# A change to a kernel

A Trainium2 kernel in Tile for eight cores. Each change is traced through the code before it is run; then its result is given, and at the end why.

## The inputs

From the reference program:

~~~python
D_MODEL = 1024
BATCH = 1
SEQ = 512
DEPTH = 1
SSD_EXPAND = 2
D_INNER = SSD_EXPAND * D_MODEL
SSD_HEAD_DIM = 64
SSD_HEADS = D_INNER // SSD_HEAD_DIM
SSD_GROUPS = 8
SSD_STATE = 128
SSD_CONV = 5
SSD_CHUNK = 128
CONV_DIM = D_INNER + 2 * SSD_GROUPS * SSD_STATE
ATTN_HEAD_DIM = 64
ATTN_Q_HEADS = D_MODEL // ATTN_HEAD_DIM
ATTN_KV_HEADS = 4
ATTN_WIDTH = ATTN_Q_HEADS * ATTN_HEAD_DIM
KV_WIDTH = ATTN_KV_HEADS * ATTN_HEAD_DIM
WINDOW = 128
BLOCK = 128
N_BUCKETS = 32
MAX_DISTANCE = 128
D_FF = 4 * D_MODEL
EPS = 1e-6
IN_SPLITS = (D_INNER, CONV_DIM, 2 * SSD_HEADS, ATTN_WIDTH, KV_WIDTH, KV_WIDTH, 2 * D_MODEL)
N_IN = sum(IN_SPLITS)
kernel_name = 'hybrid_ssd_swa_encoder'
_drawn_inputs = setup_float32
def setup_float32(seed: int = 0) -> dict:
    key = jax.random.key(0)
    ks = jax.random.split(key, 24)
    f32 = jnp.float32
    nrm = lambda k, shape, s: jax.random.normal(k, shape, f32) * s
    gain = lambda k, shape: 1.0 + 0.05 * jax.random.normal(k, shape, f32)
    dt0 = jnp.exp(jax.random.uniform(ks[10], (DEPTH, 2, SSD_HEADS), f32, math.log(1e-3), math.log(1e-1)))
    return {
        'x': jax.random.normal(ks[0], (BATCH, SEQ, D_MODEL), f32),
        'pre_mix_norm': gain(ks[1], (DEPTH, D_MODEL)),
        'w_in': nrm(ks[2], (DEPTH, D_MODEL, N_IN), D_MODEL ** -0.5),
        'b_gate': nrm(ks[3], (DEPTH, 2 * D_MODEL), 0.1),
        'conv_w': nrm(ks[4], (DEPTH, SSD_CONV, 1, CONV_DIM), SSD_CONV ** -0.5),
        'conv_b': nrm(ks[5], (DEPTH, CONV_DIM), 0.02),
        'dt_bias': dt0 + jnp.log(-jnp.expm1(-dt0)),
        'a_log': jnp.log(jax.random.uniform(ks[6], (DEPTH, 2, SSD_HEADS), f32, 1.0, 16.0)),
        'd_skip': gain(ks[7], (DEPTH, SSD_HEADS)),
        'ssd_norm': gain(ks[8], (DEPTH, D_INNER)),
        'w_ssd_out': nrm(ks[9], (DEPTH, D_INNER, D_MODEL), D_INNER ** -0.5),
        'attn_sink': nrm(ks[11], (DEPTH, ATTN_Q_HEADS), 0.5),
        'rel_bias_table': nrm(ks[12], (N_BUCKETS, ATTN_Q_HEADS), 0.5),
        'w_attn_out': nrm(ks[13], (DEPTH, ATTN_WIDTH, D_MODEL), ATTN_WIDTH ** -0.5),
        'w_o': nrm(ks[14], (DEPTH, D_MODEL, D_MODEL), D_MODEL ** -0.5),
        'post_mix_norm': gain(ks[15], (DEPTH, D_MODEL)),
        'pre_mlp_norm': gain(ks[16], (DEPTH, D_MODEL)),
        'w_mlp_in': nrm(ks[17], (DEPTH, D_MODEL, D_FF), D_MODEL ** -0.5),
        'w_mlp_out': nrm(ks[18], (DEPTH, D_FF, D_MODEL), D_FF ** -0.5),
        'post_mlp_norm': gain(ks[19], (DEPTH, D_MODEL)),
    }
def setup_float32(seed=0):
    import zlib
    import numpy as np
    out = dict(_drawn_inputs(seed))
    spreads = {}
    factors = {'d_skip': 3.011, 'attn_sink': 8.0, 'conv_b': 2.76}
    for name, (base, spread) in spreads.items():
        noise = np.random.default_rng([zlib.crc32(name.encode()), seed]).standard_normal(out[name].shape)
        drawn = base * np.exp(spread * noise) if base else spread * noise
        out[name] = __import__('jax').numpy.asarray(drawn.astype(out[name].dtype))
    for name, factor in factors.items():
        out[name] = (out[name] * factor).astype(out[name].dtype)
    return out
def setup_inputs():
    return {k: jnp.asarray(v).astype(jnp.bfloat16) for k, v in setup_float32(0).items()}
~~~

## The kernel

This version passes the check below.

~~~python
from concourse import mybir
import concourse.bass as bass
import numpy as np
import ml_dtypes
BF = mybir.dt.bfloat16
F32 = mybir.dt.float32
OP = mybir.AluOpType
AF = mybir.ActivationFunctionType
AX = mybir.AxisListType
ALL = ("core_a", "core_b", "hbm")
NEG = -1e30
EPS = 1e-6
W_X, W_B, W_C, W_DT, W_Q, W_K, W_V, W_G = 2048, 4096, 5120, 6144, 6208, 7232, 7488, 7744
BUCKET_START = [0, 1, 2, 3, 4, 5, 6, 7, 8, 12, 16, 23, 32, 46, 64, 91]
def input_shard_spec():
    return {
        "ssd_norm": (None, ALL),
        "w_ssd_out": (None, ALL, None),
        "d_skip": (None, ALL),
        "rel_bias_table": (None, ALL),
        "attn_sink": (None, ALL),
        "dt_bias": (None, None, ALL),
        "a_log": (None, None, ALL),
    }
def _constants():
    i = np.arange(128)
    ident = np.eye(128)
    upper = (i[:, None] <= i[None, :]).astype(np.float64)
    lower = (i[:, None] >= i[None, :]).astype(np.float64)
    mask_f = np.where(i[None, :] >= i[:, None], 0.0, NEG)
    mask_b = np.where(i[None, :] <= i[:, None], 0.0, NEG)
    ones = np.ones((128, 128))
    sel = np.zeros((128, 8, 128))
    for dh in range(8):
        sel[dh, dh, :] = 1.0
        sel[8 + dh, dh, :] = 1.0
    ind = np.zeros((8, 4, 128))
    for hl in range(2):
        for c in range(4):
            ind[hl * 4 + c, c, :] = 1.0
    hot = np.zeros((128, 512))
    for m in range(511):
        rel = m - 255
        n = abs(rel)
        if n > 128:
            hot[32, m] = NEG
        else:
            b = max(k for k in range(16) if BUCKET_START[k] <= n)
            hot[b + (16 if rel > 0 else 0), m] = 1.0
    bf = lambda a: np.ascontiguousarray(a).astype(ml_dtypes.bfloat16)
    return (bf(np.concatenate([ident, upper, lower, mask_f, mask_b], 1)), bf(sel[0:16].reshape(16, -1)),
            bf(ind.reshape(8, -1)), bf(hot[0:33]))
def kernel(tc, ins, outs):
    nc = tc.nc
    V, S, G, T = nc.vector, nc.scalar, nc.gpsimd, nc.tensor
    GROUP = [list(range(8))]
    pid = nc.partition_id()
    cdram, sdram, idram, hdram = (nc.inline_tensor(c, name="const%d" % i) for i, c in enumerate(_constants()))
    x = ins["x"][0]
    w_in = ins["w_in"][0].rearrange("(k p) c -> p k c", p=128)
    with tc.sbuf_pool(name="sb", bufs=1) as sb, \
            tc.sbuf_pool(name="wk", bufs=2) as wk, \
            tc.psum_pool(name="pm", bufs=3) as pm, \
            tc.psum_pool(name="pt", bufs=2) as pt, \
            tc.psum_pool(name="pa", bufs=3) as pa, \
            tc.tile_pool(name="dr", bufs=1, space=bass.MemoryType.DRAM) as dr:
        def mm(shape=(128, 512), dt=F32):
            return pm.tile(list(shape), dt, name="mm")
        def tp(shape):
            t_ = pt.tile([128, 1024], BF, name="tp")
            n = int(np.prod(shape[1:]))
            v = t_[0:shape[0], 0:n]
            return v if len(shape) == 2 else v.rearrange("p (a b) -> p a b", a=shape[1])
        def at():
            return pa.tile([128, 512], F32, name="at")
        zt = sb.tile([1, 128], BF, name="zt")
        G.memset(zt[:], 0.0)
        mark = sb.tile([1, 8], F32, name="mark")
        eps = sb.tile([128, 1], F32, name="eps")
        V.memset(eps[:], EPS)
        sched = tc.manual_schedule(engines={mybir.EngineType.Activation, mybir.EngineType.PE})
        sched.__enter__()
        warm = sb.tile([128, 512], BF, name="warm", tag="sq")
        V.memset(warm[:], 0.0)
        wps = at()
        for i in range(8):
            T.matmul(wps[:], warm[:, 0:128], warm[:], start=True, stop=True)
        xh = sb.tile([128, 2, 4, 1024], BF, name="xh", tag="a16")
        xt = xh[:, 0]
        for t in range(4):
            nc.sync.dma_start(out=xt[:, t, :], in_=x[t * 128:(t + 1) * 128, :])
        cst = sb.tile([128, 640], BF, name="cst")
        S.dma_start(out=cst[:, 0:128], in_=cdram[:, 0:128])
        S.preload_act_table_set("natural_log_exp_and_others")
        ident, upper, lower, mask_f, mask_b = (cst[:, 128 * n:128 * n + 128] for n in range(5))
        def rows(ap, k):
            return ap.rearrange("(k p) -> k p", k=k)
        g1r = sb.tile([8, 128], BF, name="g1r")
        S.dma_start(out=g1r[:], in_=rows(ins["pre_mix_norm"][0], 8))
        tab = sb.tile([64, 2], BF, name="tab")
        G.memset(tab[32:33, :], 1.0)
        S.dma_start(out=tab[0:32, :], in_=ins["rel_bias_table"][:, :])
        hot = sb.tile([33, 512], BF, name="hot")
        S.dma_start(out=hot[:], in_=hdram[:, :])
        small = sb.tile([128, 16], BF, name="small")
        m8 = sb.tile([128, 4, 8, 128], BF, name="m8", tag="m8")
        sel0, selb, wq = m8[:, 0], m8[:, 1], m8[:, 2]
        wkk = m8[:, 3].rearrange("p k (a f) -> p k a f", a=2)
        csr = sb.tile([128, 512], BF, name="csr", tag="csr")
        for t_ in (csr, sel0, selb):
            V.memset(t_[:] if t_ is csr else t_, 0.0)
        prow = sb.tile([32, 128], BF, name="prow")
        G.memset(prow[:], 0.0)
        cw = ins["conv_w"][0, :, 0, :]
        cb = ins["conv_b"][0]
        ch_off = [pid * 256, pid * 256 + 128, pid * 128 + 2048, pid * 128 + 3072]
        for t in range(4):
            G.dma_start(out=prow[5 * t:5 * t + 5, :], in_=cw[:, bass.ds(ch_off[t], 128)])
        G.dma_start(out=prow[20:22, :], in_=rows(cb[bass.ds(pid * 256, 256)], 2))
        G.dma_start(out=prow[22:24, :], in_=cb[2048:4096].rearrange("(h c) -> h c", h=2)[:, bass.ds(pid * 128, 128)])
        G.dma_start(out=prow[24:26, :], in_=rows(ins["ssd_norm"][0], 2))
        G.dma_start(out=prow[26:28, :], in_=rows(ins["b_gate"][0][bass.ds(pid * 256, 256)], 2))
        dsk = sb.tile([128, 4], BF, name="dsk")
        G.dma_start(out=dsk[:], in_=ins["d_skip"][0:1, :].broadcast_to([128, 4]))
        snk = sb.tile([128, 2], BF, name="snk")
        G.dma_start(out=snk[:], in_=ins["attn_sink"][0:1, :].broadcast_to([128, 2]))
        xo = sb.tile([128, 512], BF, name="xo")
        for b in range(2):
            G.dma_start(out=xo[64 * b:64 * b + 64, :], in_=x[bass.ds(pid * 64, 64), 512 * b:512 * b + 512])
        prow2 = sb.tile([8, 128], BF, name="prow2")
        G.dma_start(out=prow2[:], in_=rows(ins["pre_mlp_norm"][0], 8))
        wxz = sb.tile([128, 8, 512], BF, name="wxz", tag="wxz")
        wgb = sb.tile([128, 8, 512], BF, name="wgb", tag="wgb")
        wvd = sb.tile([128, 8, 72], BF, name="wvd")
        kvh = pid // 2
        def wload(out, col, n):
            nc.sync.dma_start(out=out, in_=w_in[:, :, bass.ds(col, n)])
        for d in range(2):
            wload(wvd[:, :, 64 + 4 * d:68 + 4 * d], pid * 4 + (W_DT + 32 * d), 4)
        wload(wvd[:, :, 0:64], kvh * 64 + W_V, 64)
        nc.sync.dma_start(out=small[:, 0:8].rearrange("p (d r) -> p d r", d=2), in_=ins["dt_bias"][0].unsqueeze(0).broadcast_to([128, 2, 4]))
        nc.sync.dma_start(out=small[:, 8:16].rearrange("p (d r) -> p d r", d=2), in_=ins["a_log"][0].unsqueeze(0).broadcast_to([128, 2, 4]))
        wload(wgb[:, :, 0:128], pid * 128 + W_B, 128)
        nc.sync.dma_start(out=cst[:, 128:], in_=cdram[:, 128:])
        wload(wgb[:, :, 128:256], pid * 128 + W_C, 128)
        for t_ in (sel0, selb):
            nc.sync.dma_start(out=t_[0:16].rearrange("p a b -> p (a b)"), in_=sdram[:, :])
        nc.sync.dma_start(out=csr[32:40, :], in_=idram[:, :])
        wload(wxz[:, :, 0:256], pid * 256 + W_X, 256)
        wload(wq, pid * 128 + W_Q, 128)
        wload(wkk[:, :, 0, :], kvh * 64 + W_K, 64)
        tabb = sb.tile([64, 2, 128], BF, name="tabb")
        V.tensor_copy(tabb[0:33], tab[0:33, :].unsqueeze(2).broadcast_to([33, 2, 128]))
        scr = dr.tile([2, 128, 512], BF, name="scr")
        vec = sb.tile([128, 2, 512], BF, name="vec", tag="v2")
        bias = sb.tile([128, 2, 386], BF, name="bias")
        def bulk(out, name, k0, c0=0, c1=1024):
            k = out.shape[1]
            return nc.sync.dma_start(out=out, in_=ins[name][0].rearrange("(k p) c -> p k c", p=128)[:, k0:k0 + k, c0:c1])
        def behind(inst, *after):
            for a_ in after:
                tc.add_manual_dep(inst.ins, a_.ins.name, mybir.DependencyInfo(mybir.DependencyClass.Sync, mybir.DependencyReason.DATA), reason="load after exchange")
        def behind_all(insts, after):
            for i_ in insts:
                behind(i_, after)
        w1_home = ["w1a", "w1e", "ws0", "ws1", "ws2", "ws3", "m8", "cv"]
        w2_home = ["wxz", "hT", "wgb", "ecs", "wa0", "wa1", ("ex0", "ex1"), ("ey0", "ey1")]
        w1, w2 = [], []
        def load_w1(i, k0=0, k1=8):
            if k0 == 0:
                w1.append(sb.tile([128, 8, 512], BF, name="w1_%d" % i, tag=w1_home[i]))
            return bulk(w1[i][:, k0:k1, :], "w_mlp_in", k0, 512 * i, 512 * i + 512)
        def load_w2(i):
            tags = w2_home[i] if type(w2_home[i]) is tuple else (w2_home[i],)
            n, loads = 4 // len(tags), []
            for m, tag in enumerate(tags):
                w = sb.tile([128, n, 1024], BF, name="w2_%d_%d" % (i, m), tag=tag)
                loads.append(bulk(w[:], "w_mlp_out", 4 * i + n * m))
                w2.extend(w[:, k, :] for k in range(n))
            return loads
        ones = sb.tile([128, 3, 128], BF, name="ones")
        for n, val in enumerate((1.0, 1.0 / 256, 1.0 / 1024)):
            G.memset(ones[:, n], val)
        ones1, ones256, ones1024 = (ones[:, n] for n in range(3))
        ss = sb.tile([128, 4], F32, name="ss")
        rs = sb.tile([128, 4], F32, name="rs")
        lnv = sb.tile([128, 4], F32, name="lnv")
        hT = sb.tile([128, 8, 512], BF, name="hT", tag="hT")
        g1f = sb.tile([128, 8], F32, name="g1f")
        junk = sb.tile([128, 2, 1024], BF, name="junk", tag="z4")
        with tc.high_priority(), tc.manual_schedule(engines={mybir.EngineType.DVE}):
            bank = lambda: pa.tile([128, 4, 256], BF, name="at")
            hp = [[mm((128, 4, 256), BF), mm((128, 4, 256), BF)], [mm((128, 4, 256), BF), bank()]]
            def evac(k, h, on_act):
                src, dst, g = hp[h][k // 4][:, k % 4, :], hT[:, k, 256 * h:256 * h + 256], g1f[:, k:k + 1]
                if on_act:
                    S.activation(dst, src, AF.Copy, scale=g)
                else:
                    V.tensor_scalar(out=dst, in0=src, scalar1=g, scalar2=None, op0=OP.mult)
            def square(t):
                if t % 2 == 0:
                    S.activation(junk[:, 0], xt[:, t, :], AF.Square, accum_out=ss[:, t:t + 1])
                else:
                    V.scalar_tensor_tensor(out=junk[:, 1], in0=xt[:, t, :], scalar=1.0, in1=xt[:, t, :],
                                           op0=OP.mult, op1=OP.mult, accum_out=ss[:, t:t + 1])
            def scale(t):
                S.activation(lnv[:, t:t + 1], ss[:, t:t + 1], AF.Ln, bias=eps[:], scale=1.0 / 1024)
                S.activation(rs[:, t:t + 1], lnv[:, t:t + 1], AF.Exp, scale=-0.5)
                V.tensor_scalar(out=xh[:, 1, t], in0=xt[:, t, :], scalar1=rs[:, t:t + 1], scalar2=None, op0=OP.mult)
            def turn(t, dummies=0):
                for k in range(8):
                    T.transpose(hp[t // 2][k // 4][:, k % 4, (t % 2) * 128:(t % 2) * 128 + 128], xh[:, 1, t, k * 128:(k + 1) * 128], ident)
                for _ in range(dummies):
                    T.matmul(wps[:], warm[:, 0:128], warm[:], start=True, stop=True)
            gps = tp([128, 8])
            T.transpose(gps, g1r[:], ident[0:8, 0:8])
            square(0)
            square(1)
            V.tensor_copy(g1f[:], gps)
            scale(0)
            scale(1)
            square(2)
            square(3)
            turn(0)
            turn(1)
            scale(2)
            turn(2, 2)
            scale(3)
            turn(3, 2)
            for k in range(8):
                evac(k, 0, k in (0, 2, 4, 6, 7))
            for k in range(8):
                evac(k, 1, k in (2, 6))
        class Proj:
            def __init__(self, lhs, done):
                self.lhs, self.done, self.k = lhs, done, 0
            def run(self, n=8):
                if self.k == 0:
                    self.ps = mm()
                for _ in range(n):
                    k = self.k
                    T.matmul(self.ps[:], self.lhs(k), hT[:, k, :], start=k == 0, stop=k == 7)
                    self.k += 1
                if self.k == 8:
                    self.done(self.ps)
        vps = mm((128, 4, 128))
        for t in range(4):
            for k in range(8):
                T.matmul(vps[:, t, 0:72], hT[:, k, t * 128:(t + 1) * 128], wvd[:, k, :], start=k == 0, stop=k == 7)
        vt = sb.tile([128, 4, 64], BF, name="vt")
        S.copy(vt[:], vps[:, :, 0:64])
        cvb = sb.tile([128, 4, 516 + 640], BF, name="cvb", tag="cv")
        dg = cvb[:, :, 516:].rearrange("p t (k c) -> p t k c", k=5)
        ucv = cvb[:, :, 0:516]
        G.memset(ucv[:, :, 0:2], 0.0)
        G.memset(ucv[:, :, 514:516], 0.0)
        conv_lhs = [lambda k: wxz[:, k, 0:128], lambda k: wxz[:, k, 128:256], lambda k: wgb[:, k, 0:128], lambda k: wgb[:, k, 128:256]]
        def to_ucv(t, eng):
            def f(ps):
                eng(ucv[:, t, 2:514], ps[:])
            return f
        px = [Proj(conv_lhs[t], to_ucv(t, V.tensor_copy)) for t in range(4)]
        qk = sb.tile([128, 2, 512], BF, name="qk", tag="x2")
        qT, kT = qk[:, 0], qk[:, 1]
        pq = Proj(lambda k: wq[:, k, :], lambda ps: V.tensor_scalar(out=qT, in0=ps[:], scalar1=0.125, scalar2=None, op0=OP.mult))
        V.tensor_copy(wkk[:, :, 1, :], wkk[:, :, 0, :])
        pk = Proj(lambda k: wkk[:, k, :, :].rearrange("p a b -> p (a b)"), lambda ps: V.tensor_copy(kT, ps[:]))
        z4 = sb.tile([128, 4, 512], BF, name="zr", tag="z4")
        zr = z4[:, 0:2]
        for n, nm in enumerate(("post_mix_norm", "post_mlp_norm")):
            G.dma_start(out=z4[32 * n:32 * n + 1, 2:4, :], in_=ins[nm][0:1, :].rearrange("o (b c) -> o b c", b=2))
        pz = [Proj(lambda k, t=t: wxz[:, k, 256 + t * 128:384 + t * 128], lambda ps, t=t: S.copy(zr[:, t], ps[:])) for t in range(2)]
        gps_ = {}
        pg_ = [Proj(lambda k, t=t: wgb[:, k, 256 + t * 128:384 + t * 128], lambda ps, t=t: gps_.__setitem__(t, ps)) for t in range(2)]
        def sm(name, dt=F32, shape=(128, 4, 8)):
            return sb.tile(list(shape), dt, name=name)
        hp_ = tc.high_priority()
        hp_.__enter__()
        dtr, dta, dte, dtl, dtv = sm("dtr"), sm("dta"), sm("dte"), sm("dtl"), sm("dtv")
        V.tensor_tensor(out=dtr[:], in0=vps[:, :, 64:72], in1=small[:, 0:8].unsqueeze(1).broadcast_to([128, 4, 8]), op=OP.add)
        V.scalar_tensor_tensor(out=dta[:], in0=dtr[:], scalar=-1.0, in1=dtr[:], op0=OP.mult, op1=OP.min)
        S.activation(dte[:], dta[:], AF.Exp)
        S.activation(dtl[:], dte[:], AF.Ln, bias=1.0)
        V.scalar_tensor_tensor(out=dtv[:], in0=dtr[:], scalar=0.0, in1=dtl[:], op0=OP.max, op1=OP.add)
        ea = sm("ea", F32, (128, 8))
        S.activation(ea[:], small[:, 8:16], AF.Exp)
        av, ah, al = sm("av"), sm("ah", BF), sm("al", BF)
        V.scalar_tensor_tensor(out=av[:], in0=dtv[:], scalar=-1.0, in1=ea[:].unsqueeze(1).broadcast_to([128, 4, 8]), op0=OP.mult, op1=OP.mult)
        V.tensor_copy(ah[:], av[:])
        V.tensor_tensor(out=al[:], in0=av[:], in1=ah[:], op=OP.subtract)
        dtm, lndt = sm("dtm"), sm("lndt")
        V.tensor_scalar(out=dtm[:], in0=dtv[:], scalar1=1e-18, scalar2=None, op0=OP.max)
        S.activation(lndt[:], dtm[:], AF.Ln)
        hp_.__exit__(None, None, None)
        px[2].run(4)
        pps = tp([128, 32])
        T.transpose(pps, prow[:], ident[0:32, 0:32])
        pf = sb.tile([128, 32], F32, name="pf")
        V.tensor_copy(pf[:], pps)
        CW, CB_, NW, BG = 0, 20, 24, 26
        for t in range(4):
            for k in range(5):
                if t < 2:
                    G.tensor_scalar(out=dg[:, t, k, :], in0=ident, scalar1=pf[:, 5 * t + k:5 * t + k + 1], scalar2=None, op0=OP.mult)
                else:
                    S.activation(dg[:, t, k, :], ident, AF.Copy, scale=pf[:, 5 * t + k:5 * t + k + 1])
        dgd = sb.tile([128, 2, 128], BF, name="dgd")
        bgh = sb.tile([128, 2], F32, name="bgh")
        V.tensor_scalar(out=bgh[:], in0=pf[:, BG:BG + 2], scalar1=0.5, scalar2=None, op0=OP.mult)
        dskf = sb.tile([128, 2], F32, name="dskf")
        for j in range(2):
            V.tensor_copy(dskf[64 * j:64 * j + 64, :], dsk[64 * j:64 * j + 64, :].rearrange("p (h j) -> p h j", j=2)[:, :, j])
        for q in range(2):
            S.activation(dgd[:, q, :], ident, AF.Copy, scale=dskf[:, q:q + 1])
        px[2].run(4)
        px[3].run(4)
        for a in range(2):
            bps = at()
            T.matmul(bps[:], tabb[0:33, a, :], hot[:], start=True, stop=True)
            S.copy(vec[:, a, :], bps[:])
            nc.sync.dma_start(out=scr[a], in_=vec[:, a, :])
        wload(wxz[:, :, 256:512], pid * 256, 256)
        for a in range(2):
            flat = scr[a].flatten()
            nc.sync.dma_start(out=bias[:, a, 1:385],
                        in_=flat[127:127 + 128 * 511].rearrange("(p f) -> p f", f=511)[:, 0:384])
            V.tensor_copy(bias[:, a, 0:1], snk[:, a:a + 1])
            V.tensor_copy(bias[:, a, 385:386], snk[:, a:a + 1])
        wload(wgb[:, :, 256:512], pid * 256 + W_G, 256)
        wao = [sb.tile([128, 4, 1024], BF, name="wao%d" % i, tag="wa%d" % i) for i in range(2)]
        wso = sb.tile([128, 2, 1024], BF, name="wso")
        for i in range(2):
            bulk(wao[i][:], "w_attn_out", 4 * i)
        bulk(wso[:], "w_ssd_out", 0)
        wo = sb.tile([128, 8, 1024], BF, name="wo", tag="a16")
        bulk(wo[:], "w_o", 0)
        for i in range(6):
            load_w1(i)
        csp = mm((128, 2, 4, 8))
        for d, tri in ((0, upper), (1, lower)):
            for n, src in enumerate((ah, al)):
                T.matmul(csp[:, 0, :, 4 * d:4 * d + 4], tri, src[:, :, 4 * d:4 * d + 4], start=n == 0, stop=n == 1)
        for n, src in enumerate((ah, al)):
            T.matmul(csp[:, 1], ones1, src[:], start=n == 0, stop=n == 1)
        hp_ = tc.high_priority()
        hp_.__enter__()
        cs = sm("cs", F32, (128, 2, 4, 8))
        V.tensor_copy(cs[:], csp[:])
        cshl = sm("cshl", BF, (128, 4, 16))
        V.tensor_copy(cshl[:, :, 0:8], cs[:, 0])
        V.tensor_tensor(out=cshl[:, :, 8:16], in0=cs[:, 0], in1=cshl[:, :, 0:8], op=OP.subtract)
        sbias, bhl = sm("sbias"), sm("bhl", BF, (128, 8, 2, 4))
        V.tensor_tensor(out=sbias[:], in0=lndt[:], in1=cs[:, 0], op=OP.subtract)
        sbv = sbias[:].rearrange("p c d -> p d c")
        V.tensor_copy(bhl[:, :, 0], sbv)
        V.tensor_tensor(out=bhl[:, :, 1], in0=sbv, in1=bhl[:, :, 0], op=OP.subtract)
        wsum, wexp, dec = sm("wsum"), sm("wexp", BF), sm("dec")
        V.tensor_tensor(out=wsum[:], in0=sbias[:], in1=cs[:, 1], op=OP.add)
        S.activation(wexp[:], wsum[:], AF.Exp)
        S.activation(dec[:], cs[:, 1], AF.Exp)
        hp_.__exit__(None, None, None)
        px[3].run(4)
        px[0].run(8)
        hp_ = tc.high_priority()
        hp_.__enter__()
        crp = tp([16, 4, 128])
        for c in range(4):
            T.transpose(crp[:, c, :], cshl[:, c, :], ident)
        V.tensor_copy(csr[0:16, :], crp.rearrange("p a b -> p (a b)"))
        brp = tp([40, 8, 128])
        for dh in range(8):
            T.transpose(brp[32:40, dh, :], bhl[:, dh].rearrange("p a b -> p (a b)"), ident)
        V.tensor_copy(selb[32:40], brp[32:40])
        hp_.__exit__(None, None, None)
        Es = [sb.tile([128, 4, 512], BF, name="Es%d" % d, tag="ey%d" % d) for d in range(2)]
        ecs = sb.tile([128, 8, 512], BF, name="ecs", tag="ecs")[:, :, 0:384]
        def decay(dh):
            d = dh // 4
            lo = 128 if d == 0 else 0
            ep, dp = at(), at()
            T.matmul(ep[:, 0:384], sel0[:, dh, :], csr[:, lo:lo + 384], start=True, stop=True)
            T.matmul(dp[:], selb[:, dh, :], csr[:], start=True, stop=False)
            T.matmul(dp[:].rearrange("p (c l) -> p c l", c=4), ident,
                     (mask_f if d == 0 else mask_b).unsqueeze(1).broadcast_to([128, 4, 128]), start=False, stop=True)
            S.activation(ecs[:, dh, :], ep[:, 0:384], AF.Exp)
            S.activation(Es[d][:, dh % 4, :], dp[:], AF.Exp)
            if d == 1:
                G.tensor_tensor(out=Es[0][:, dh - 4, :], in0=Es[0][:, dh - 4, :], in1=Es[1][:, dh - 4, :], op=OP.add)
        def conv(t):
            cps = mm()
            for k in range(5):
                T.matmul(cps[:], dg[:, t, k, :], ucv[:, t, k:k + 512], start=k == 0, stop=k == 4)
            return lambda: S.activation(xc[:, t, :], cps[:], AF.Silu, bias=pf[:, CB_ + t:CB_ + t + 1])
        xc = sb.tile([128, 4, 512], BF, name="xc")
        decay(0)
        px[1].run(4)
        decay(4)
        px[1].run(4)
        decay(1)
        pq.run(4)
        decay(5)
        pq.run(4)
        decay(2)
        pk.run(4)
        decay(6)
        pk.run(4)
        decay(3)
        silu_b = conv(2)
        decay(7)
        silu_c = conv(3)
        silu_b()
        silu_c()
        conv(0)()
        conv(1)()
        S.preload_act_table_set("natural_log_exp_and_others")
        sendA = sb.tile([128, 8, 3, 64], BF, name="sendA")
        xtok = sb.tile([128, 4, 3, 128], BF, name="xtok")
        xw = sb.tile([128, 4, 2, 4, 64], BF, name="xw", tag="ex0")
        hst = sb.tile([128, 2, 4, 256], BF, name="hst", tag="ex1")
        cbs = sb.tile([128, 512], BF, name="cbs", tag="cbs")
        def token_major(c):
            xp = tp([128, 3, 128])
            for t in range(3):
                T.transpose(xp[:, t, :], xc[:, t, c * 128:(c + 1) * 128], ident)
            V.tensor_copy(xtok[:, c], xp)
            for d in range(2):
                if (d == 0 and c == 3) or (d == 1 and c == 0):
                    continue
                G.tensor_tensor(out=xw[:, c, d], in0=xtok[:, c, 0:2, :].rearrange("p a (b f) -> p (a b) f", b=2),
                                in1=wexp[:, c, 4 * d:4 * d + 4].unsqueeze(2).broadcast_to([128, 4, 64]), op=OP.mult)
        def state(d, n):
            c = ([0, 1, 2] if d == 0 else [3, 2, 1])[n]
            nxt = 1 if d == 0 else -1
            sp = mm((128, 256))
            T.matmul(sp[:], xtok[:, c, 2, :], xw[:, c, d].rearrange("p a b -> p (a b)"), start=True, stop=True)
            if n == 0:
                V.tensor_copy(hst[:, d, c + nxt, :], sp[:])
            else:
                tmp = wk.tile([128, 256], F32, name="stmp")
                V.tensor_tensor(out=tmp[:].rearrange("p (a b) -> p a b", a=4),
                                in0=hst[:, d, c, :].rearrange("p (a b) -> p a b", a=4),
                                in1=dec[:, c, 4 * d:4 * d + 4].unsqueeze(2).broadcast_to([128, 4, 64]), op=OP.mult)
                V.tensor_tensor(out=hst[:, d, c + nxt, :], in0=sp[:], in1=tmp[:], op=OP.add)
        def scores(b):
            k0, k1 = max(b - 1, 0), min(b + 1, 3)
            nk = k1 - k0 + 1
            lo = 129 if b == 0 else 0
            wd = nk * 128 + 1
            q0 = 0 if b == 0 else 1
            sp = [at(), at()]
            for a in range(2):
                T.matmul(sp[a][:, 0:wd], ident, bias[:, a, lo:lo + wd], start=True, stop=False)
            for a in range(2):
                T.matmul(sp[a][:, q0:q0 + nk * 128], qT[64 * a:64 * a + 64, b * 128:(b + 1) * 128],
                         kT[64 * a:64 * a + 64, k0 * 128:(k1 + 1) * 128], start=False, stop=True)
            nm = wk.tile([128, 2], F32, name="nm")
            for a in range(2):
                V.tensor_reduce(out=nm[:, a:a + 1], in_=sp[a][:, 0:wd], axis=AX.X, op=OP.max, negate=True)
            p = wk.tile([128, 2, 385], BF, name="p")
            den = wk.tile([128, 2], F32, name="den")
            for a in range(2):
                S.activation(p[:, a, 0:wd], sp[a][:, 0:wd], AF.Exp, bias=nm[:, a:a + 1], accum_out=den[:, a:a + 1])
            return b, p, den, k0, nk, q0
        def turned(b, p, den, k0, nk, q0):
            pT = wk.tile([128, 2, 3, 128], BF, name="pT")
            for a in range(2):
                pp = tp([128, 3, 128])
                for k in range(nk):
                    T.transpose(pp[:, k, :], p[:, a, q0 + k * 128:q0 + (k + 1) * 128], ident)
                V.tensor_copy(pT[:, a, 0:nk, :], pp[:, 0:nk, :])
            return b, pT, den, k0, nk
        def values(b, pT, den, k0, nk):
            rv = wk.tile([128, 2], F32, name="rv")
            V.reciprocal(rv[:], den[:])
            po = mm((128, 2, 64))
            for a in range(2):
                for k in range(nk):
                    T.matmul(po[:, a, :], pT[:, a, k, :], vt[:, k0 + k, :], start=k == 0, stop=k == nk - 1)
            on = wk.tile([128, 2, 64], BF, name="on")
            V.tensor_tensor(out=on[:], in0=po[:], in1=rv[:].unsqueeze(2).broadcast_to([128, 2, 64]), op=OP.mult)
            return b, on
        def back(b, on):
            oT = tp([128, 128])
            T.transpose(oT, on[:].rearrange("p a f -> p (a f)"), ident)
            V.tensor_copy(sendA[:, 2 * b:2 * b + 2, 0, :], oT.rearrange("p (s f) -> p s f", s=2))
        sc0 = scores(0)
        cbp = mm((128, 4, 128))
        for c in range(4):
            T.matmul(cbp[:, c, :], xc[:, 2, c * 128:(c + 1) * 128], xc[:, 3, c * 128:(c + 1) * 128], start=True, stop=True)
        V.tensor_copy(cbs[:], cbp[:].rearrange("p a b -> p (a b)"))
        token_major(0)
        token_major(3)
        sc1 = scores(1)
        token_major(1)
        token_major(2)
        for r in range(4):
            for d in range(2):
                dh = 4 * d + r
                lo = 128 if d == 0 else 0
                (V if d == 0 else G).tensor_tensor(out=ecs[:, dh, :], in0=xc[:, 3, lo:lo + 384], in1=ecs[:, dh, :], op=OP.mult)
            V.tensor_tensor(out=Es[0][:, r, :], in0=Es[0][:, r, :], in1=cbs[:], op=OP.mult)
        cwt, Ms = ecs, Es[0]
        pz[0].run(8)
        t0 = turned(*sc0)
        pz[1].run(8)
        load_w1(6)
        load_w1(7)
        load_w2(0)
        state(0, 0)
        state(1, 0)
        v0 = values(*t0)
        sc2 = scores(2)
        t1 = turned(*sc1)
        state(0, 1)
        state(1, 1)
        back(*v0)
        v1 = values(*t1)
        sc3 = scores(3)
        pg_[0].run(4)
        t2_ = turned(*sc2)
        pg_[0].run(4)
        state(0, 2)
        state(1, 2)
        back(*v1)
        v2 = values(*t2_)
        pg_[1].run(4)
        t3_ = turned(*sc3)
        pg_[1].run(4)
        back(*v2)
        back(*values(*t3_))
        pps2 = tp([128, 8])
        T.transpose(pps2[:], prow2[:], ident[0:8, 0:8])
        pg = sb.tile([128, 8], F32, name="pg")
        V.tensor_copy(pg[:], pps2[:])
        zs = sb.tile([128, 2, 512], BF, name="zs")
        for t in range(2):
            S.activation(zs[:, t, :], zr[:, t, :], AF.Silu)
        for t in range(2):
            S.activation(sendA[:, :, 1 + t, :], gps_[t][:].rearrange("p (s f) -> p s f", s=8), AF.Tanh,
                         bias=bgh[:, t:t + 1], scale=0.5)
        S.preload_act_table_set("natural_log_exp_and_others")
        u2 = sb.tile([128, 2, 512], BF, name="u2", tag="v2")
        sq = sb.tile([128, 2, 512], BF, name="sq", tag="sq")
        for q in range(2):
            yp = mm()
            T.matmul(yp[:], dgd[:, q, :], xc[:, q, :], start=True, stop=False)
            for c in range(4):
                for j in range(2):
                    r = 2 * q + j
                    terms = [(xtok[:, c, q, 64 * j:64 * j + 64], Ms[:, r, c * 128:(c + 1) * 128])]
                    if c > 0:
                        terms.append((hst[:, 0, c, 64 * r:64 * r + 64], cwt[:, r, (c - 1) * 128:c * 128]))
                    if c < 3:
                        terms.append((hst[:, 1, c, 64 * r:64 * r + 64], cwt[:, 4 + r, c * 128:(c + 1) * 128]))
                    for n, (l, rr) in enumerate(terms):
                        T.matmul(yp[64 * j:64 * j + 64, c * 128:(c + 1) * 128], l, rr, start=False,
                                 stop=c == 3 and n == len(terms) - 1)
            V.tensor_tensor(out=u2[:, q, :], in0=yp[:], in1=zs[:, q, :], op=OP.mult)
            S.activation(sq[:, q, :], u2[:, q, :], AF.Square)
        u3 = sb.tile([128, 2, 512], BF, name="u3", tag="f0")
        for q in range(2):
            V.tensor_scalar(out=u3[:, q, :], in0=u2[:, q, :], scalar1=pf[:, NW + q:NW + q + 1], scalar2=None, op0=OP.mult)
        vp = mm()
        for q in range(2):
            T.matmul(vp[:], ones256, sq[:, q, :], start=q == 0, stop=q == 1)
        yl = sb.tile([128, 512], F32, name="yl", tag="f1")
        yr = sb.tile([128, 512], BF, name="yr", tag="yr")
        S.activation(yl[:], vp[:], AF.Ln, bias=eps[:])
        S.activation(yr[:], yl[:], AF.Exp, scale=-0.5)
        yn = sb.tile([128, 2, 512], BF, name="yn", tag="f1")
        for q in range(2):
            V.tensor_tensor(out=yn[:, q, :], in0=u3[:, q, :], in1=yr[:], op=OP.mult)
        recvA = sb.tile([128, 8, 3, 64], BF, name="recvA")
        sendP = [sb.tile([128, 8, 4, 64], BF, name="sendP%d" % h, tag="ex%d" % h) for h in range(2)]
        recvP = [sb.tile([128, 8, 4, 64], BF, name="recvP%d" % h, tag="ey%d" % h) for h in range(2)]
        with tc.manual_schedule(engines={mybir.EngineType.Pool}):
            with tc.collective(replica_groups=GROUP, shared_outs=[recvA[:]], sems=1) as cc:
                inc = cc.remote_dma_broadcast_einops(recvA[:].rearrange("p s a f -> p s (a f)"), sendA[:].rearrange("p s a f -> p s (a f)"),
                                                     remote_sem=cc.sems[0], rearrange="R p S f -> S p R f")
                sent = G.memset(mark[:, 0:1], 0.0)
                cc.wait_inc(cc.sems[0], inc, acquire=[recvA[:]])
        behind_all(load_w2(1), sent)
        behind_all(load_w2(2), sent)
        def fill(n):
            ps = at()
            for _ in range(n):
                T.matmul(ps[:], ident, cst[:, 0:512], start=True, stop=True)
        def zero(ps):
            T.matmul(ps, zt[:], cst[0:1, 0:int(np.prod(ps.shape[1:]))], start=True, stop=False)
        def gated(out, rank0, n, ps):
            V.scalar_tensor_tensor(out=out.rearrange("p (r a) f -> p r (a f)", a=2), in0=recvA[:, rank0:rank0 + n, 1:3, :].rearrange("p r a f -> p r (a f)"),
                                   scalar=1.0, in1=ps.rearrange("p (r a) f -> p r (a f)", a=2), op0=OP.add, op1=OP.mult)
        pair = sb.tile([128, 128], F32, name="pair")
        for b in range(2):
            V.tensor_tensor(out=pair[:, 64 * b:64 * b + 64], in0=ident[:, 0:64], in1=ident[:, 64:128], op=OP.add)
        V.tensor_scalar(out=pair[:], in0=pair[:], scalar1=1.0 / 1024, scalar2=None, op0=OP.mult)
        pat = at()[:].rearrange("p (j f) -> p j f", f=64)
        for j in range(8):
            for k in range(8):
                T.matmul(pat[:, j, :], wao[k // 4][:, k % 4, j * 128:(j + 1) * 128], recvA[:, k, 0, :], start=k == 0, stop=k == 7)
        with tc.manual_schedule(engines={mybir.EngineType.Pool}):
            with tc.collective(replica_groups=GROUP, shared_outs=[t_[:] for t_ in recvP], sems=2) as cc:
                incs = []
                for h in range(2):
                    for j in range(4):
                        ps = (at if j % 2 else mm)()
                        for q in range(2):
                            T.matmul(ps[:], wso[:, q, (4 * h + j) * 128:(4 * h + j + 1) * 128], yn[:, q, :], start=q == 0, stop=q == 1)
                        (V.tensor_copy if j % 2 else S.copy)(sendP[h][:, :, j, :], ps[:].rearrange("p (s f) -> p s f", s=8))
                    incs.append(cc.remote_dma_broadcast_einops(recvP[h][:].rearrange("p s a f -> p s (a f)"), sendP[h][:].rearrange("p s a f -> p s (a f)"),
                                                               remote_sem=cc.sems[h], rearrange="R p S f -> S p R f"))
                sent = G.memset(mark[:, 1:2], 0.0)
                for h in range(2):
                    cc.wait_inc(cc.sems[h], incs[h], acquire=[recvP[h][:]])
        ga = sb.tile([128, 8, 64], BF, name="ga", tag="f0")
        gated(ga[:], 4, 4, pat)
        pmx = mm()
        def mix(src, ks, last):
            for k in ks:
                for b in range(2):
                    T.matmul(pmx[64 * b:64 * b + 64, :], src[:, k, :], wo[:, k, 512 * b:512 * b + 512], start=False,
                             stop=last and k == ks[-1])
        zero(pmx[:])
        mix(ga, range(8), False)
        gbc = []
        for n, tag in enumerate(("csr", "sq")):
            gp = at()
            for b in range(2):
                T.matmul(gp[64 * b:64 * b + 64, :], ones[32 * n:32 * n + 1, 0, 0:64], z4[32 * n:32 * n + 1, 2 + b, :], start=True, stop=True)
            gbc.append(sb.tile([128, 512], BF, name="gbc%d" % n, tag=tag))
            S.copy(gbc[n][:], gp[:])
        gs = sb.tile([128, 8, 64], BF, name="gs", tag="x2")
        for h in range(2):
            pss = at()[:, 0:256]
            for r in range(8):
                T.matmul(pss, ident, recvP[h][:, r].rearrange("p a f -> p (a f)"), start=r == 0, stop=r == 7)
            gated(gs[:, 4 * h:4 * h + 4, :], 2 * h, 2, pss.rearrange("p (j f) -> p j f", f=64))
            if h == 0:
                fill(1)
        mix(gs, range(4), False)
        mix(gs, range(4, 8), True)
        for i in range(3, 8):
            behind_all(load_w2(i), sent)
        def inv_rms(src, scale, name, fills):
            q = sb.tile([128, 512], BF, name=name + "q", tag="nq")
            ssq = sb.tile([128, 1], F32, name=name + "s")
            S.activation(q[:], src, AF.Square, scale=scale, accum_out=ssq[:])
            vps = at()[:, 0:1]
            T.matmul(vps, pair[:], ssq[:], start=True, stop=True)
            fill(fills)
            l = sb.tile([128, 1], F32, name=name + "l")
            rr = sb.tile([128, 1], F32, name=name + "r")
            S.activation(l[:], vps, AF.Ln, bias=eps[:])
            S.activation(rr[:], l[:], AF.Exp, scale=-0.5)
            return rr
        fill(3)
        r2 = inv_rms(pmx[:], 0.5, "n2", 4)
        tg = sb.tile([128, 512], F32, name="tg", tag="v2")
        V.scalar_tensor_tensor(out=tg[:], in0=pmx[:], scalar=0.5, in1=gbc[0][:], op0=OP.mult, op1=OP.mult)
        x2b = sb.tile([128, 512], BF, name="x2b", tag="cbs")
        V.scalar_tensor_tensor(out=x2b[:], in0=tg[:], scalar=r2[:], in1=xo[:], op0=OP.mult, op1=OP.add)
        x2p = tp([128, 4, 128])
        for a in range(4):
            T.transpose(x2p[:, a], x2b[:, 128 * a:128 * a + 128], ident)
        fill(3)
        h2v = sb.tile([128, 2, 4, 64], BF, name="h2", tag="yr")
        for a in range(0, 4, 2):
            V.tensor_tensor(out=h2v[:, :, a:a + 2, :], in0=x2p[:, a:a + 2].rearrange("p a (b f) -> p b a f", b=2),
                            in1=pg[:].rearrange("p (b a) -> p b a", b=2)[:, :, a:a + 2].unsqueeze(3).broadcast_to([128, 2, 2, 64]), op=OP.mult)
        hid = sb.tile([128, 32, 64], BF, name="hid", tag="z4")
        def up(q):
            ps = mm((128, 8, 64))
            for f in range(8 * q, 8 * q + 8):
                for n, k in enumerate((0, 4, 1, 5, 2, 6, 3, 7)):
                    T.matmul(ps[:, f % 8, :], w1[f // 4][:, k, (f % 4) * 128:(f % 4) * 128 + 128], h2v[:, k // 4, k % 4, :],
                             start=n == 0, stop=n == 7)
            return ps
        def act(q, ps):
            rl = wk.tile([128, 8, 64], BF, name="rl", tag="u")
            V.scalar_tensor_tensor(out=rl[:], in0=ps[:], scalar=0.0, in1=r3, op0=OP.max, op1=OP.mult)
            S.activation(hid[:, 8 * q:8 * q + 8, :], rl[:], AF.Square)
        ps0 = up(0)
        q3 = sb.tile([128, 8, 64], BF, name="q3", tag="nq")
        S.activation(q3[:].rearrange("p k f -> p (k f)"), x2p.rearrange("p a f -> p (a f)"), AF.Square)
        v3 = at()[:, 0:64]
        for k in range(8):
            T.matmul(v3, ones1024, q3[:, k, :], start=k == 0, stop=k == 7)
        l3 = sb.tile([128, 64], F32, name="l3")
        r3 = sb.tile([128, 64], F32, name="r3")
        S.activation(l3[:], v3, AF.Ln, bias=eps[:])
        S.activation(r3[:], l3[:], AF.Exp, scale=-0.5)
        r3 = r3[:].unsqueeze(1).broadcast_to([128, 8, 64])
        act(0, ps0)
        act(1, up(1))
        x2 = sb.tile([128, 512], F32, name="x2", tag="x2")
        V.scalar_tensor_tensor(out=x2[:], in0=tg[:], scalar=r2[:], in1=xo[:], op0=OP.mult, op1=OP.add)
        act(2, up(2))
        act(3, up(3))
        pf2 = mm()
        zero(pf2[:])
        for f in range(32):
            for b in range(2):
                T.matmul(pf2[64 * b:64 * b + 64, :], hid[:, f, :], w2[f][:, 512 * b:512 * b + 512], start=False, stop=f == 31)
        r4 = inv_rms(pf2[:], 1.0, "n4", 0)
        t4 = sb.tile([128, 512], F32, name="t4", tag="f0")
        V.tensor_tensor(out=t4[:], in0=pf2[:], in1=gbc[1][:], op=OP.mult)
        ot = sb.tile([128, 512], BF, name="ot", tag="yr")
        oall = sb.tile([128, 2, 8, 256], BF, name="oall", tag="w1a")
        dst = outs[0][0].rearrange("(r t) (b h c) -> b h t r c", t=64, b=2, h=2)
        with tc.collective(replica_groups=GROUP, shared_outs=[oall[:]], sems=2) as cc:
            for h in range(2):
                V.scalar_tensor_tensor(out=ot[:, 256 * h:256 * h + 256], in0=t4[:, 256 * h:256 * h + 256], scalar=r4[:],
                                       in1=x2[:, 256 * h:256 * h + 256], op0=OP.mult, op1=OP.add)
            incs = [cc.remote_dma_broadcast_einops(oall[:, h], ot[:, 256 * h:256 * h + 256], remote_sem=cc.sems[h], repeat="R p f -> S p R f")
                    for h in range(2)]
            for h in range(2):
                cc.wait_inc(cc.sems[h], incs[h], acquire=[oall[:, h]])
        for h in range(2):
            nc.sync.dma_start(out=dst[0, h], in_=oall[0:64, h])
            S.dma_start(out=dst[1, h], in_=oall[64:128, h])
        sched.__exit__(None, None, None)
~~~

## The check

Each version is built for the chip and then run in the instruction-level simulator with its race detector on. The run must end, and the outputs must be finite and agree with the reference within bounds. A version can fail by a data race, a semaphore race, a deadlock, NaN or inf, wrong values, a read of memory that it has not written, or a refusal by the build. The simulator fills memory that was never written with NaN and refuses most reads of bytes that still belong to an earlier tile. Tile gives a tile its slot at its first write; tiles of one tag take their slots in the order in which the code first writes them, while other ready work may be reordered; a deadlock over slots is found when the kernel is built. The race detector takes semaphore waits and drains, with what follows from them, as order. Queue order serves between TensorE's matmuls and transposes, except in the row-tile case below; on another engine it does not order a compute instruction's write after an earlier compute instruction's read, whatever the distance. It also counts as data races, when nothing orders them, two engines on one PSUM bank and 32-partition quadrant, reads included; two matmuls from different row tiles of one tiling mode into one bank and quadrant; and two Pool instructions in which different Q7 cores both read or both write the same 16 partitions, the cores being counted from each operand's start partition. A wait on an engine's compute instruction covers its earlier compute instructions. Most reads of SBUF or PSUM bytes last written under another tensor's name are refused, padding included.

## Change 1, to the kernel above

~~~diff
--- before.py
+++ after.py
@@ -163,8 +163,8 @@
         def behind_all(insts, after):
             for i_ in insts:
                 behind(i_, after)
-        w1_home = ["w1a", "w1e", "ws0", "ws1", "ws2", "ws3", "m8", "cv"]
-        w2_home = ["wxz", "hT", "wgb", "ecs", "wa0", "wa1", ("ex0", "ex1"), ("ey0", "ey1")]
+        w1_home = ["w1a", "w1e", "ws0", "ws1", "ws2", "m8", "cv", "wxz"]
+        w2_home = ["hT", "wgb", "ecs", "wa0", "wa1", ("ex0", "ex1"), ("ey0", "ey1"), "w1a"]
         w1, w2 = [], []
         def load_w1(i, k0=0, k1=8):
             if k0 == 0:
@@ -334,7 +334,7 @@
         bulk(wso[:], "w_ssd_out", 0)
         wo = sb.tile([128, 8, 1024], BF, name="wo", tag="a16")
         bulk(wo[:], "w_o", 0)
-        for i in range(6):
+        for i in range(5):
             load_w1(i)
         csp = mm((128, 2, 4, 8))
         for d, tri in ((0, upper), (1, lower)):
@@ -503,9 +503,8 @@
         pz[0].run(8)
         t0 = turned(*sc0)
         pz[1].run(8)
-        load_w1(6)
-        load_w1(7)
-        load_w2(0)
+        for i in range(5, 8):
+            load_w1(i)
         state(0, 0)
         state(1, 0)
         v0 = values(*t0)
@@ -560,27 +559,6 @@
         u3 = sb.tile([128, 2, 512], BF, name="u3", tag="f0")
         for q in range(2):
             V.tensor_scalar(out=u3[:, q, :], in0=u2[:, q, :], scalar1=pf[:, NW + q:NW + q + 1], scalar2=None, op0=OP.mult)
-        vp = mm()
-        for q in range(2):
-            T.matmul(vp[:], ones256, sq[:, q, :], start=q == 0, stop=q == 1)
-        yl = sb.tile([128, 512], F32, name="yl", tag="f1")
-        yr = sb.tile([128, 512], BF, name="yr", tag="yr")
-        S.activation(yl[:], vp[:], AF.Ln, bias=eps[:])
-        S.activation(yr[:], yl[:], AF.Exp, scale=-0.5)
-        yn = sb.tile([128, 2, 512], BF, name="yn", tag="f1")
-        for q in range(2):
-            V.tensor_tensor(out=yn[:, q, :], in0=u3[:, q, :], in1=yr[:], op=OP.mult)
-        recvA = sb.tile([128, 8, 3, 64], BF, name="recvA")
-        sendP = [sb.tile([128, 8, 4, 64], BF, name="sendP%d" % h, tag="ex%d" % h) for h in range(2)]
-        recvP = [sb.tile([128, 8, 4, 64], BF, name="recvP%d" % h, tag="ey%d" % h) for h in range(2)]
-        with tc.manual_schedule(engines={mybir.EngineType.Pool}):
-            with tc.collective(replica_groups=GROUP, shared_outs=[recvA[:]], sems=1) as cc:
-                inc = cc.remote_dma_broadcast_einops(recvA[:].rearrange("p s a f -> p s (a f)"), sendA[:].rearrange("p s a f -> p s (a f)"),
-                                                     remote_sem=cc.sems[0], rearrange="R p S f -> S p R f")
-                sent = G.memset(mark[:, 0:1], 0.0)
-                cc.wait_inc(cc.sems[0], inc, acquire=[recvA[:]])
-        behind_all(load_w2(1), sent)
-        behind_all(load_w2(2), sent)
         def fill(n):
             ps = at()
             for _ in range(n):
@@ -590,6 +568,46 @@
         def gated(out, rank0, n, ps):
             V.scalar_tensor_tensor(out=out.rearrange("p (r a) f -> p r (a f)", a=2), in0=recvA[:, rank0:rank0 + n, 1:3, :].rearrange("p r a f -> p r (a f)"),
                                    scalar=1.0, in1=ps.rearrange("p (r a) f -> p r (a f)", a=2), op0=OP.add, op1=OP.mult)
+        recvA = sb.tile([128, 8, 3, 64], BF, name="recvA")
+        sendP = [sb.tile([128, 8, 4, 64], BF, name="sendP%d" % h, tag="ex%d" % h) for h in range(2)]
+        recvP = [sb.tile([128, 8, 4, 64], BF, name="recvP%d" % h) for h in range(2)]
+        coll = tc.collective(replica_groups=GROUP, shared_outs=[t_[:] for t_ in [recvA] + recvP], sems=3)
+        cc = coll.__enter__()
+        incs = []
+        def send(dst, src):
+            n = len(incs)
+            with tc.manual_schedule(engines={mybir.EngineType.Pool}):
+                incs.append(cc.remote_dma_broadcast_einops(dst[:].rearrange("p s a f -> p s (a f)"), src[:].rearrange("p s a f -> p s (a f)"),
+                                                           remote_sem=cc.sems[n], rearrange="R p S f -> S p R f"))
+                return G.memset(mark[:, n:n + 1], 0.0)
+        def receive(n, dst):
+            with tc.manual_schedule(engines={mybir.EngineType.Pool}):
+                cc.wait_inc(cc.sems[n], incs[n], acquire=[dst[:]])
+        sent = send(recvA, sendA)
+        for i in range(2):
+            behind_all(load_w2(i), sent)
+        yl = sb.tile([128, 512], F32, name="yl", tag="f1")
+        yr = sb.tile([128, 512], BF, name="yr", tag="yr")
+        yn = sb.tile([128, 2, 512], BF, name="yn", tag="f1")
+        def partial(ps, j, q, y):
+            T.matmul(ps[:], wso[:, q, j * 128:(j + 1) * 128], y[:, q, :], start=q == 0, stop=q == 1)
+        p0 = [mm(), mm(), at(), at()]
+        vp = mm()
+        for j in range(4):
+            partial(p0[j], j, 0, u3)
+        for q in range(2):
+            T.matmul(vp[:], ones256, sq[:, q, :], start=q == 0, stop=q == 1)
+        for j in range(4):
+            partial(p0[j], j, 1, u3)
+        S.activation(yl[:], vp[:], AF.Ln, bias=eps[:])
+        S.activation(yr[:], yl[:], AF.Exp, scale=-0.5)
+        for q in range(2):
+            V.tensor_tensor(out=yn[:, q, :], in0=u3[:, q, :], in1=yr[:], op=OP.mult)
+        for j in range(4):
+            V.tensor_tensor(out=sendP[0][:, :, j, :], in0=p0[j][:].rearrange("p (s f) -> p s f", s=8),
+                            in1=yr[:].rearrange("p (s f) -> p s f", s=8), op=OP.mult)
+        receive(0, recvA)
+        send(recvP[0], sendP[0])
         pair = sb.tile([128, 128], F32, name="pair")
         for b in range(2):
             V.tensor_tensor(out=pair[:, 64 * b:64 * b + 64], in0=ident[:, 0:64], in1=ident[:, 64:128], op=OP.add)
@@ -598,20 +616,17 @@
         for j in range(8):
             for k in range(8):
                 T.matmul(pat[:, j, :], wao[k // 4][:, k % 4, j * 128:(j + 1) * 128], recvA[:, k, 0, :], start=k == 0, stop=k == 7)
-        with tc.manual_schedule(engines={mybir.EngineType.Pool}):
-            with tc.collective(replica_groups=GROUP, shared_outs=[t_[:] for t_ in recvP], sems=2) as cc:
-                incs = []
-                for h in range(2):
-                    for j in range(4):
-                        ps = (at if j % 2 else mm)()
-                        for q in range(2):
-                            T.matmul(ps[:], wso[:, q, (4 * h + j) * 128:(4 * h + j + 1) * 128], yn[:, q, :], start=q == 0, stop=q == 1)
-                        (V.tensor_copy if j % 2 else S.copy)(sendP[h][:, :, j, :], ps[:].rearrange("p (s f) -> p s f", s=8))
-                    incs.append(cc.remote_dma_broadcast_einops(recvP[h][:].rearrange("p s a f -> p s (a f)"), sendP[h][:].rearrange("p s a f -> p s (a f)"),
-                                                               remote_sem=cc.sems[h], rearrange="R p S f -> S p R f"))
-                sent = G.memset(mark[:, 1:2], 0.0)
-                for h in range(2):
-                    cc.wait_inc(cc.sems[h], incs[h], acquire=[recvP[h][:]])
+        for j in range(4, 8):
+            ps = pt.tile([128, 512], F32, name="tp")
+            for q in range(2):
+                partial(ps, j, q, yn)
+            S.copy(sendP[1][:, :, j - 4, :], ps[:].rearrange("p (s f) -> p s f", s=8))
+        sent = send(recvP[1], sendP[1])
+        for n in range(2):
+            receive(1 + n, recvP[n])
+        coll.__exit__(None, None, None)
+        for i in range(2, 7):
+            behind_all(load_w2(i), sent)
         ga = sb.tile([128, 8, 64], BF, name="ga", tag="f0")
         gated(ga[:], 4, 4, pat)
         pmx = mm()
@@ -639,8 +654,6 @@
                 fill(1)
         mix(gs, range(4), False)
         mix(gs, range(4, 8), True)
-        for i in range(3, 8):
-            behind_all(load_w2(i), sent)
         def inv_rms(src, scale, name, fills):
             q = sb.tile([128, 512], BF, name=name + "q", tag="nq")
             ssq = sb.tile([128, 1], F32, name=name + "s")
@@ -665,7 +678,7 @@
         fill(3)
         h2v = sb.tile([128, 2, 4, 64], BF, name="h2", tag="yr")
         for a in range(0, 4, 2):
-            V.tensor_tensor(out=h2v[:, :, a:a + 2, :], in0=x2p[:, a:a + 2].rearrange("p a (b f) -> p b a f", b=2),
+            h2_ = V.tensor_tensor(out=h2v[:, :, a:a + 2, :], in0=x2p[:, a:a + 2].rearrange("p a (b f) -> p b a f", b=2),
                             in1=pg[:].rearrange("p (b a) -> p b a", b=2)[:, :, a:a + 2].unsqueeze(3).broadcast_to([128, 2, 2, 64]), op=OP.mult)
         hid = sb.tile([128, 32, 64], BF, name="hid", tag="z4")
         def up(q):
@@ -693,9 +706,11 @@
         act(0, ps0)
         act(1, up(1))
         x2 = sb.tile([128, 512], F32, name="x2", tag="x2")
-        V.scalar_tensor_tensor(out=x2[:], in0=tg[:], scalar=r2[:], in1=xo[:], op0=OP.mult, op1=OP.add)
+        x2_ = V.scalar_tensor_tensor(out=x2[:], in0=tg[:], scalar=r2[:], in1=xo[:], op0=OP.mult, op1=OP.add)
+        tc.add_manual_dep(x2_.ins, h2_.ins.name, mybir.DependencyInfo(mybir.DependencyClass.NoSync, mybir.DependencyReason.SCHED_ONLY), reason="after the critical chain")
         act(2, up(2))
         act(3, up(3))
+        load_w2(7)
         pf2 = mm()
         zero(pf2[:])
         for f in range(32):
@@ -705,7 +720,7 @@
         t4 = sb.tile([128, 512], F32, name="t4", tag="f0")
         V.tensor_tensor(out=t4[:], in0=pf2[:], in1=gbc[1][:], op=OP.mult)
         ot = sb.tile([128, 512], BF, name="ot", tag="yr")
-        oall = sb.tile([128, 2, 8, 256], BF, name="oall", tag="w1a")
+        oall = sb.tile([128, 2, 8, 256], BF, name="oall", tag="w1e")
         dst = outs[0][0].rearrange("(r t) (b h c) -> b h t r c", t=64, b=2, h=2)
         with tc.collective(replica_groups=GROUP, shared_outs=[oall[:]], sems=2) as cc:
             for h in range(2):
~~~

### Trace

1. Hunks in order.
 - `w1_home`/`w2_home`: the eight w1 tiles go to w1a, w1e, ws0, ws1, ws2, m8, cv, wxz. The w2 tiles go to hT, wgb, ecs, wa0, wa1, (ex0,ex1), (ey0,ey1), w1a. ws3 disappears.
 - `range(6)` becomes `range(5)`; w1 tiles 5..7 load after `pz[1].run(8)`, and `load_w2(0)` leaves that spot.
 - The old norm and first exchange block is removed.
 - A new block opens one collective with three semaphores, untagged recvP, `send`/`receive`, partial products in mm and at banks, and sendP[0] scaled by `yr`.
 - The second collective is replaced: j = 4..7 go through pt banks, then come send, two receives and exit. Loads 2..6 follow.
 - The old load loop 3..7 is removed.
 - `h2_` and `x2_` are named and get a manual edge; `load_w2(7)` is added after `act(3, ...)`.
 - `oall` moves from w1a to w1e.

2. List indices. `load_w1` appends for i = 0..4, then 5, 6, 7, so `w1[f // 4]` for f = 0, 15, 31 reads entries 0, 3, 7, each holding columns 512·i. `load_w2` is called for 0, 1, then 2..6, then 7. Each call appends four k-slices, two per half for entries 5 and 6, so `w2[f]` is row block f for f = 0, 16, 31. Call 7 is traced before the `for f in range(32)` loop, so the list has 32 entries there.

3. Space. ws3 held [128,8,512] bf16, 8192 bytes. recvP loses ey0/ey1 and takes two tiles of 8·4·64·2 = 4096 bytes under their own names, 8192 together. `sm` shows that an untagged tile is kept apart by its name: many are live at once in a bufs=1 pool. The net is 0. oall is 2·8·256·2 = 8192 bytes, equal to w1e's tile, and w2_7 is 4·1024·2 = 8192 in w1a. ey0 and ex0 halves are 2·1024·2 = 4096, like Es, xw and sendP.

4. Does any new home still have a reader traced after its load? m8 holds sel0, selb, wq and wkk; the last readers are `decay(7)` and `pk.run(4)`, both earlier. cv holds dg and ucv; `conv(1)` is earlier. wxz is read last by `pz[1].run(8)`, the statement just before `for i in range(5, 8)`. hT and wgb are read last by `pg_[1].run(4)`, and their loads now come after the send of A, later in the text. Tile tracks these reads and holds the slot until release.

5. The other homes. ecs (`cwt`) and ey0 (`Ms`) are read by the yp loop, long before loads 2 and 6. wa0/wa1 are read by the `pat` loop, traced before loads 3 and 4. ex0/ex1 pass from xw and hst to sendP and then to w2_5; that load follows both sends and `coll.__exit__`. w1a is read by `up(0)` for f = 0..3, and `load_w2(7)` follows `act(3, up(3))`. w1e is read for f = 4..7, also `up(0)`, before oall is claimed. No tag has its order of first writes reversed.

6. Small tags. f1 takes yl, then yn: `yl` is written by Ln and read by the Exp before yn's first write. f0 takes u3, ga, t4: u3's last readers are the partials and yn's products, ahead of `gated(ga...)`. yr is now read also by the sendP[0] products; h2v, the next holder, depends on results of the exchange that those products feed.

7. PSUM slots. `p0 = [mm(), mm(), at(), at()]` and `vp = mm()` are first written in the order mm, mm, at, at, mm. That takes 3 of 3 pm slots and 2 of 3 pa slots. Could a slot never free? Earlier mm holders are gps_[0], gps_[1], yp0 and yp1. The tanh activations and the u2 products release them, and none waits for p0. `pat` takes the third pa slot. p0 is released by four V products that need only `yr`, which needs `vp`, which PE writes before the second round of partials. The chain has no way back to PE's later work. Next, `pmx`, both `gp` tiles and `pss` need those released slots plus pat's, and pat's reader is `gated(ga...)`, before them.

8. The pt pool. `ps = pt.tile([128, 512], F32, name="tp")` is 2048 bytes, the same as `[128, 1024]` BF, one bank. Four tiles run through two slots, each released by an `S.copy` that follows in ACT's text order. Trip j = 6 waits for the copy of j = 4, which needs that matmul pair and earlier work. PE, being manual, reaches j = 6 after j = 5. There is no cycle.

9. Are interleaved groups safe? Each p0[j] sits in its own bank and vp in another. `start=q == 0` clears only its own bank's bits (the Trainium skill's PSUM page confines the zero region to one bank), so the q = 1 round adds properly. All use K = 128 and one row tile.

10. Arithmetic. p0[j] = Σ_q wso·u3, laid out as [channel, 512 tokens]. `yr` comes from `ones256`, whose product gives every partition the same column value, so multiplying after the contraction equals contracting yn. The view "p (s f)" splits tokens by destination on all three operands alike. j = 4..7 use yn, as before. The V product has one PSUM input and one SBUF input, both from partition 0; the PSUM page allows one PSUM tensor.

11. The collective. The Pool text is: send A, memset mark 0, wait sems[0], send P0, memset mark 1, send P1, memset mark 2, wait sems[1], wait sems[2], with manual order in each piece. Could a core hang? Every core sends A before waiting for A, and P0 and P1 before waiting for either. P1's data need yn and PE past `pat`, which needs recvA, already received by then. No wait asks for something sent later by a peer that is itself waiting on this core.

12. Semaphores. `n = len(incs)` is taken before the append, so sends use 0, 1, 2 and `receive` 0, 1, 2 waits on the matching entry. On every core one `send` increments each semaphore, and one `wait_inc` declares its count. Mark columns 0, 1, 2 lie inside [1,8]. recvP readiness is claimed at entry; the buffers have no former tenant. recvA is read by `pat` inside the open block, after `acquire=[dst[:]]`; the lines of `tc.collective` that would forbid this are not printed.

13. Load ordering. Loads 0 and 1 follow mark 0's memset, loads 2..6 follow mark 2's. Neither memset depends on a load, and up(3) does not read w2. `load_w2(7)` has no edge behind a send, yet follows up(0) by slot. The manual edge puts x2_ after h2_, the same argument order as `behind`; h2 does not need x2, so no cycle arises. Whether `SCHED_ONLY` is a member of the enum is not shown.

14. Weighing. Slots, banks, bytes and semaphore counts all agree, and the factored norm is algebraically the same. The riskiest new access is the read of recvA by the `pat` matmuls while the collective is still open; `cc.wait_inc(cc.sems[n], incs[n], acquire=[dst[:]])` for n = 0 closes it. The remaining doubt lies in unprinted builder rules for a long-lived collective. The forecast is a pass.

Verdict before the run: it passes the check (chance of passing: 80 in 100).

### Result

The version passed the check.

## Why change 1 passed

A near version failed with a data race:

~~~text
concourse.bass_interp.WorkerRaceCondition: Worker process crashed during simulation: 1 (exit code 1), 3 (exit code 1), 4 (exit code 1), 6 (exit code 1), 7 (exit code 1), 8 (exit code 1)
Worker 1 raised bass_rust.RaceCondition: Multi-core race on recvA_935: prior op issued by core 0, current op issued by core 0 (detected on core 0)
READ(recvA_935) without proper synchronization with prior op WRITE(recvA_935) that updates collective_0_88 to 2, but this READ only waited on collective_0_88 >= 0.
[cut]
~~~

From that version to this one:

~~~diff
--- before.py
+++ after.py
@@ -581,4 +581,7 @@
                                                            remote_sem=cc.sems[n], rearrange="R p S f -> S p R f"))
                 return G.memset(mark[:, n:n + 1], 0.0)
+        def receive(n, dst):
+            with tc.manual_schedule(engines={mybir.EngineType.Pool}):
+                cc.wait_inc(cc.sems[n], incs[n], acquire=[dst[:]])
         sent = send(recvA, sendA)
         for i in range(2):
@@ -604,4 +607,5 @@
             V.tensor_tensor(out=sendP[0][:, :, j, :], in0=p0[j][:].rearrange("p (s f) -> p s f", s=8),
                             in1=yr[:].rearrange("p (s f) -> p s f", s=8), op=OP.mult)
+        receive(0, recvA)
         send(recvP[0], sendP[0])
         pair = sb.tile([128, 128], F32, name="pair")
@@ -619,7 +623,6 @@
             S.copy(sendP[1][:, :, j - 4, :], ps[:].rearrange("p (s f) -> p s f", s=8))
         sent = send(recvP[1], sendP[1])
-        with tc.manual_schedule(engines={mybir.EngineType.Pool}):
-            for n, dst in enumerate([recvA] + recvP):
-                cc.wait_inc(cc.sems[n], incs[n], acquire=[dst[:]])
+        for n in range(2):
+            receive(1 + n, recvP[n])
         coll.__exit__(None, None, None)
         for i in range(2, 7):
~~~

The easiest place to break is the read of `recvA[:, k, 0, :]` by the `pat` matmuls, because that read now happens while the three-semaphore collective is still open. `cc.wait_inc` executes nothing by default. It declares the count that a semaphore will reach, and this core's later accesses to the buffers in `acquire=` then wait for it. The declaration therefore has to be traced before the first reader.

Here `receive(0, recvA)` stands after the `sendP[0]` products and before the `pat` loop, so the matmuls and the later `gated` reads wait for `cc.sems[0]`.

The near version made all three declarations in one loop after `send(recvP[1], sendP[1])`, below the `pat` loop. Its message reports a READ of `recvA_935` that waited only for `collective_0_88 >= 0`, against a WRITE that updates that semaphore to 2. The reader is likely a `pat` matmul, since those are the reads of `recvA` above the loop; the message does not name the instruction. The rule comes from the tools' settled behaviour, and the message agrees with it.

The two `recvP` declarations still precede `pss`, the first reader of those tiles.

On a chip. No chip run of this version is shown, and a pass in the simulator leaves that open.

The trace in hindsight. Step 12 decided it, with step 14: `acquire=[dst[:]]` for n = 0 stands ahead of `pat`. Step 11 is false in "The Pool text is: send A, memset mark 0, wait sems[0], send P0": Pool executes no such wait by default; later accesses to the acquired buffers wait, and `send(recvP[0], sendP[0])` does not access `recvA`, so it is not held for A. Step 11's conclusion that no core hangs survives. Step 12 left open the unprinted lines of `tc.collective`, and step 13 whether `SCHED_ONLY` exists; the pass settles both for this build. The counts in step 3 (8192 against 2·4096) and step 7 (3 pm and 2 pa slots before `pat`) recount correctly. Step 7 is inexact in "need only `yr`": each of the four V products also reads `p0[j]` and so needs its q = 1 partial, which PE issues right after `vp`; the conclusion that no slot deadlocks survives.

To carry over. When exchanges are merged into one open collective, check that the `wait_inc` naming each receive buffer in `acquire=` is traced before that buffer's first reader; a later declaration leaves the reader unordered.
